# A change to a kernel

A Trainium2 kernel in raw Bass. Each change is traced through the code before it is run; then its result is given, and at the end why.

## The inputs

From the reference program:

~~~python
D_MODEL = 1024
BATCH = 1
SEQ = 512
DEPTH = 1
HEAD_DIM = 64
A_Q_HEADS = 8
A_KV_HEADS = 2
A_WINDOW = 128
B_GROUPS = ((128, 1), (512, 4), (2048, 16))
B_HEADS_PER_GROUP = 8
A_WIDTH = A_Q_HEADS * HEAD_DIM
B_WIDTH = B_HEADS_PER_GROUP * HEAD_DIM
N_BRANCHES = 2
N_BUCKETS = 32
MAX_DISTANCE = 1024
REL_HEADS = A_Q_HEADS + len(B_GROUPS) * B_HEADS_PER_GROUP
PROJ_SIZES = (A_WIDTH, A_KV_HEADS * HEAD_DIM, A_KV_HEADS * HEAD_DIM,
              len(B_GROUPS) * B_WIDTH, len(B_GROUPS) * B_WIDTH, len(B_GROUPS) * B_WIDTH,
              A_WIDTH, B_WIDTH, N_BRANCHES * D_MODEL)
IN_WIDTH = sum(PROJ_SIZES)
EPS = 1e-6
NEG_INF = -1e30
DEPTH_2 = 2
D_MIX = D_MODEL
A_HEADS = 4
A_WIDTH_2 = A_HEADS * HEAD_DIM
A_CHUNK = 128
B_HEADS = 8
B_DK = 64
B_DV = 64
B_WIDTH_2 = B_HEADS * B_DV
B_CONV = 4
B_CHUNK = 64
C_HEADS = 4
C_DK = 32
C_DV = 64
C_KEY = C_HEADS * C_DK
C_WIDTH = C_HEADS * C_DV
C_RANK = 16
C_TAU = 16.0
C_CHUNK = 64
D_FF = 2816
EPS_2 = 1e-5
def setup_inputs(seed=0):
    out = dict(first_inputs(seed))
    for name, value in second_inputs(seed + 1).items():
        if name != "x":
            out[name + "_2"] = value
    return out
def setup_inputs(seed=0):
    import zlib
    import numpy as np
    out = dict(_drawn_inputs(seed))
    spreads = {}
    factors = {'norm_gain': 8.0,
     'q_norm_a': 8.0,
     'k_norm_a': 8.0,
     'q_norm_b': 8.0,
     'k_norm_b': 8.0,
     'sink_a': 8.0,
     'b_merge': 8.0,
     'sgu_ln_g_2': 8.0,
     'sgu_ln_b_2': 58.326,
     'sgu_b_2': 3.52,
     'gdn_norm_g_2': 2.719,
     'gla_gate_up_2': 3.661,
     'gla_gate_b_2': 8.0,
     'gla_norm_g_2': 5.053}
    for name, (base, spread) in spreads.items():
        noise = np.random.default_rng([zlib.crc32(name.encode()), seed]).standard_normal(out[name].shape)
        drawn = base * np.exp(spread * noise) if base else spread * noise
        out[name] = jnp.asarray(drawn.astype(out[name].dtype))
    for name, factor in factors.items():
        out[name] = (out[name] * factor).astype(out[name].dtype)
    return out
~~~

## The kernel

This version passes the check below. Parts that the changes do not touch are left out, as marked.

~~~python
from contextlib import ExitStack
from itertools import chain
import numpy as np
import concourse.bass as bass
from concourse import mybir
F32 = mybir.dt.float32
F32R = mybir.dt.float32r
ALU = mybir.AluOpType
ACT = mybir.ActivationFunctionType
AXX = mybir.AxisListType.X
P = 128
TOK = 512
# ... lines 13 to 20 left out
CH = 64
NCH = TOK // CH
PAIRS = 4
# ... lines 24 to 70 left out
def slots():
    steps = [(6, 7), (8, 9), (10, 11)] + [(12 + 3 * i, 13 + 3 * i, 14 + 3 * i) for i in range(13)]
    share, last = {}, {0: -5, 1: -5, 2: -4, 3: -3, 4: -2, 5: -1}
    for n, tiles in enumerate(steps):
# ... lines 75 to 77 left out
        for j, w in size:
            u = 8 * n + min(7, int(8 * (at + w / 2) / total))
            share[u] = share.get(u, 0) + 1
            last[j] = u
# ... lines 82 to 84 left out
    last[TILES - 1] = UNITS + 2
    return share, last
# ... lines 87 to 111 left out
def const_columns():
# ... lines 113 to 126 left out
    put("upper64", i <= j)
# ... lines 128 to 145 left out
CONST_AT, CONSTS = const_columns()
NC = CONSTS.shape[1]
# ... lines 148 to 152 left out
PAIR_DVE = 9
SIGNALS = {
# ... lines 155 to 167 left out
    "first_params_in": "first block's parameters",
# ... lines 169 to 178 left out
    "ln_shift": "the mean of the first four tiles",
# ... lines 180 to 185 left out
    "half_hi": "ScalarE has rounded the first half of the chunk after a norm",
# ... lines 187 to 194 left out
    "conv_first": "first tap (ScalarE)",
# ... lines 196 to 206 left out
    "gla_half": "TensorE: scores, then outputs of the first two heads",
# ... lines 208 to 245 left out
    "tile_done": "the first tile of a chunk of the first block is in PSUM",
# ... lines 247 to 256 left out
    "stat_pad": "columns behind the last group's maxima and sums are set",
# ... lines 258 to 265 left out
    "merge_gate": "sigmoid of a chunk's first tile",
# ... lines 267 to 271 left out
    "pair_turned": "the first step's entries transposed in PSUM",
    "pair_dve": "VectorE's steps",
    "pair_act": "ScalarE's",
    "pair_pool": "GpSimd's",
# ... lines 276 to 278 left out
    "level_x": "X = (L masked) T in PSUM",
# ... lines 280 to 282 left out
    "level_l": "masked L",
# ... lines 284 to 294 left out
def program(nc, stream, pk, sg, consts, bias_consts, rel, p1, x_in, out):
    with ExitStack() as ctx:
# ... lines 297 to 318 left out
        const = sb("cst", 196, [P, NC])
# ... lines 320 to 324 left out
        pT = sb("pT", 136, [P, PAIRS, NCH, CH])
        LT = sb("LT", 144, [P, PAIRS, NCH, CH])
        Tm = sb("Tm", 152, [P, PAIRS, NCH, CH])
        TT = sb("TT", 160, [P, PAIRS, NCH, CH])
        tmp = sb("tmp", 168, [P, 6, TOK])
# ... lines 330 to 361 left out
        ps = nc.alloc_psum_tensor("ps", [P, 8, TOK], F32)
# ... lines 363 to 365 left out
        nwT, u_own = Tm, LT
# ... lines 367 to 401 left out
        def C(name):
            a, w = CONST_AT[name]
            return const[:, a:a + w]
        sel = C("sel").rearrange("p (a b) -> p a b", a=PAIRS)
        seln = C("seln").rearrange("p (a b) -> p a b", a=2)
        head_mean2 = C("head_mean").rearrange("p (b i) -> p b i", b=2)[:, :, 0]
        def bc(v, n=NCH):
            return v.unsqueeze(1).to_broadcast([P, n, v.shape[1]])
        def col(v):
            return v.unsqueeze(2).to_broadcast([P, v.shape[1], CH])
        def chunks(v):
            return v.rearrange("p (c t) -> p c t", t=CH)
# ... lines 414 to 437 left out
        def norm_columns(l, pe, g, tiles, bank, src):
            for t in range(tiles):
                pe.wait_ge(s["head_square"], l * NORMED + FIRST[g] + t + 1)
                for m in range(4):
                    c = 16 * g + 8 * t + 2 * m
                    mm = nc.tensor.matmul(ps[:, bank, c:c + 2], tmp[:, src + t, m * P:(m + 1) * P], head_mean2, start=True, stop=True)
            mm.then_inc(s["head_ms"], 1)
        def norm_spread(l, pe, g, t, bank):
            pe.wait_ge(s["head_rstd"], l * GROUPS + g + 1)
            for m in range(4):
                for b in range(2):
                    c = 16 * g + 8 * t + 2 * m + b
                    mm = nc.tensor.matmul(ps[64 * b:64 * b + 64, bank, m * P:(m + 1) * P], ncol[:, 1, c:c + 1].to_broadcast([P, 64]), C("ident"), start=True, stop=True)
            mm.then_inc(s["head_spread"], 1)
        def norm_rows(l, pe, g):
            pe.wait_ge(s["head_square"], l * NORMED + FIRST[g] + 4)
            for a, m in enumerate(ROW_SLOTS):
                mm = nc.tensor.matmul(ps[32 * a:32 * a + 32, 5, :], C("head_rows"), tmp[:, m, :], start=True, stop=True)
            mm.then_inc(s["head_ms"], 1)
        def row_spread(l, pe, g, a, bank):
            nc.tensor.matmul(ps[:, bank, :], sel[32 * a:32 * a + 8, 0, :], tmp[32 * a:32 * a + 8, 0, :], start=True, stop=True).then_inc(s["head_spread"], 1)
        def row_roots(l, act, g):
            act.wait_ge(s["head_ms"], l * GROUPS + g + 1)
            nc.scalar.activation(tmp[:, 0, :], ps[:, 5, :], ACT.Sqrt, scale=64.0, bias=eps_col("eps_l2")).then_inc(s["head_std"], 1)
        def row_reciprocals(l, dve, g):
            dve.wait_ge(s["head_std"], l * GROUPS + g + 1)
            nc.vector.reciprocal(tmp[:, 0, :], tmp[:, 0, :]).then_inc(s["head_rstd"], 1)
        def norm_squares(l, act, g, tiles, dst):
            if g:
                act.wait_ge(s["head_ms"], l * GROUPS + g)
            for t, tile in enumerate(tiles):
                nc.scalar.activation(tmp[:, dst + t, :], tile, ACT.Square).then_inc(s["head_square"], 1)
# ... lines 470 to 485 left out
        def between(l, pe, j, q):
# ... lines 487 to 502 left out
            if at in ((7, 2), (7, 3)):
                pe.wait_ge(*((s["gla_dve"], l * 16 + 6) if q == 2 else (s["gla_half"], l * 2 + 1)))
                for c in range(NCH):
                    for h in (0, 1) if q == 2 else (2, 3):
                        a = 256 * (h // 2) + c // 2 * CH
                        mm = te.matmul(ps[64 * (c % 2):64 * (c % 2) + 64, 6 + h % 2, a:a + CH], tmp[32 * h:32 * h + 32, 1, c * CH:(c + 1) * CH],
# ... lines 509 to 519 left out
            if at == (8, 2):
                pe.wait_ge(s["gla_dve"], l * 16 + 7)
                pe.sem_inc(s["apart_pe"], 1)
                for t in range(4):
                    mm = te.transpose(ps[:, 5, t * P:(t + 1) * P], cqk[:, 1, t * P:(t + 1) * P], C("ident"))
# ... lines 525 to 585 left out
        def in_products_act(l, act, round_chunk):
            ac = nc.scalar
            into = {IN_AU: (au, ACT.Gelu_apprx_tanh), IN_AV: (av, ACT.Gelu_apprx_tanh), IN_CR: (cr, ACT.Silu)}
            for j in range(IN_Z):
# ... lines 590 to 607 left out
                if j == IN_CR:
                    act.wait_ge(s["gla_dve"], l * 16 + 3)
                    ac.activation(tmp[:, 0, :], bcum[:, :], ACT.Exp, scale=1 / 16).then_inc(s["gla_gate_act"], 1)
                    ac.activation(tmp[:, 1, :], bcum[:, :], ACT.Exp, scale=-1 / 16).then_inc(s["gla_gate_act"], 1)
                    ac.activation(gtA[:, :], chunks(bcum[:, :])[:, :, 63], ACT.Exp, scale=1 / 16).then_inc(s["gla_gate_act"], 1)
                    act.wait_ge(s["gla_dve"], l * 16 + 4)
                    ac.activation(tmp[:, 2, :], tmp[:, 2, :], ACT.Exp, scale=1 / 16).then_inc(s["gla_gate_act"], 1)
# ... lines 615 to 637 left out
        def gates_act(l, act):
# ... lines 639 to 642 left out
            ac.activation(tmp[32:40, 3, :], rows[32:40, :], ACT.Abs, bias=params[32:40, PK_DT:PK_DT + 1]).then_inc(s["gate_act"], 1)
# ... lines 644 to 646 left out
            ac.activation(tmp[32:40, 3, :], tmp[32:40, 3, :], ACT.Exp, scale=-1.0).then_inc(s["gate_act"], 1)
# ... lines 648 to 651 left out
            ac.activation(tmp[32:40, 3, :], tmp[32:40, 3, :], ACT.Ln, bias=1.0).then_inc(s["gate_act"], 1)
            ac.activation(decay_sum[0:8, :], rows[0:8, :], ACT.Sigmoid).then_inc(s["gate_act"], 1)
        def in_products_dve(l, dve, rest_chunk):
            ve = nc.vector
            a0 = l * 16
            for j in range(IN_Z):
# ... lines 658 to 705 left out
                if c == 1:
                    dve.wait_ge(s["gla_pe"], l * 4 + 1)
                    up4 = C("upper64").unsqueeze(1).to_broadcast([P, 4, CH])
# ... lines 709 to 721 left out
        def gates_dve(l, dve):
# ... lines 723 to 729 left out
            ve.tensor_tensor_scan(bcum[:, :], C("keep"), la[:, :], 0.0, ALU.mult, ALU.add).then_inc(s["gla_dve"], 1)
            dve.wait_ge(s["gla_dve"], a0 + 3)
            ve.tensor_tensor(chunks(tmp[:, 2, :]), chunks(bcum[:, :])[:, :, 63].unsqueeze(2).to_broadcast([P, NCH, CH]), chunks(bcum[:, :]),
# ... lines 733 to 736 left out
            ve.tensor_tensor(rows[32:40, :], rows[32:40, :], tmp[32:40, 3, :], ALU.add).then_inc(s["gate_dve"], 1)
# ... lines 738 to 740 left out
            ve.tensor_tensor_scan(decay_sum[32:40, :], C("keep")[32:40, :], rows[32:40, :], 0.0, ALU.mult, ALU.add).then_inc(s["gate_dve"], 1)
        def decayed_qk(l, dve):
# ... lines 743 to 745 left out
            ve.scalar_tensor_tensor(out=cqk[:, 0, :], in0=cqk[:, 0, :], scalar=32.0 ** -0.5, in1=tmp[:, 0, :], op0=ALU.mult, op1=ALU.mult).then_inc(s["gla_dve"], 1)
            ve.tensor_tensor(tmp[:, 1, :], tmp[:, 1, :], cqk[:, 1, :], ALU.mult).then_inc(s["gla_dve"], 1)
            dve.wait_ge(s["gla_gate_act"], l * 7 + 7)
            dve.wait_ge(s["gla_dve"], a0 + 6)
            ve.tensor_tensor(cqk[:, 1, :], cqk[:, 1, :], tmp[:, 2, :], ALU.mult).then_inc(s["gla_dve"], 1)
# ... lines 751 to 787 left out
                dve.wait_ge(s["gla_dve"], a0 + 9 + c)
            ve.memset(exp_a[0:1, 1:2], 0.0).then_inc(s["gla_dve"], 1)
        TURNED = (3, 0, 0, 1)
        V_BANK = (1, 1, 2, 3)
        K_BANK = (5, 4, 6, 7)
        def mixer_pe(l, pe, chunk_q, out_early):
            te = nc.tensor
            d0 = l * PAIR_DVE * PAIRS
            def pair(pr):
                if pr:
                    pe.wait_ge(s["pair_dve"], d0 + (pr - 1) * PAIR_DVE + 5)
                else:
                    pe.wait_ge(s["head_normed"], l * NORMED + 8)
                pe.sem_inc(s["apart_pe"], 1)
                for c in range(NCH):
                    for b in (0, 64):
                        te.matmul(ps[b:b + 64, 4, c * CH:(c + 1) * CH], kT[b:b + 64, pr, c * CH:(c + 1) * CH],
                                  qT[b:b + 64, pr, c * CH:(c + 1) * CH], start=True, stop=True)
                if pr:
                    pe.wait_ge(s["pair_act"], l * 8 + pr * 2 - 1)
                    pe.wait_ge(s["pair_dve"], d0 + (pr - 1) * PAIR_DVE + 7)
                else:
                    pe.wait_ge(s["head_normed"], l * NORMED + 10)
                    pe.wait_ge(s["head_std"], l * GROUPS + 3)
                    pe.sem_inc(s["apart_pe"], 1)
                te.matmul(ps[:, 5, :], sel[32:40, pr, :], decay_sum[32:40, :], start=True, stop=True)
                te.matmul(ps[:, 6, :], sel[0:8, pr, :], decay_sum[0:8, :], start=True, stop=True)
                for c in range(NCH):
                    for b in (0, 64):
                        mm = te.matmul(ps[b:b + 64, 7, c * CH:(c + 1) * CH], kT[b:b + 64, pr, c * CH:(c + 1) * CH],
                                       kT[b:b + 64, pr, c * CH:(c + 1) * CH], start=True, stop=True)
                mm.then_inc(s["pair_ps"], 1)
            def turned(pr):
                pe.wait_ge(s["pair_dve"], d0 + pr * PAIR_DVE + 8)
                pe.sem_inc(s["apart_pe"], 1)
                for c in range(NCH):
                    for b in (0, 64):
                        mm = te.matmul(ps[b:b + 64, TURNED[pr], c * CH:(c + 1) * CH], tmp[b:b + 64, 4 + pr % 2, c * CH:(c + 1) * CH],
                                       C("eye64")[b:b + 64, :], start=True, stop=True)
                mm.then_inc(s["pair_turned"], 1)
            def by_token(src, pr, bank):
                for c in range(NCH):
                    for b in (0, 64):
                        mm = te.matmul(ps[b:b + 64, bank, c * CH:(c + 1) * CH], src[b:b + 64, pr, c * CH:(c + 1) * CH],
                                       C("eye64")[b:b + 64, :], start=True, stop=True)
                mm.then_inc(s["by_token_ps"], 1)
            def first_t_done(pr):
                pe.wait_ge(s["pair_dve"], d0 + (pr + 1) * PAIR_DVE + 3)
            def z_tile(j, t):
                if t == 0:
                    pe.wait_ge(evac[j % 2], n_evac(l, j % 2, OFF_IN) + j // 2)
                chunk_q(l, OFF_IN, j, j % 2, lambda q: between(l, pe, j, q), tiles=(t,))
            z_tile(IN_Z, 0)
            pair(0)
            z_tile(IN_Z, 1)
            pair(1)
            pe.wait_ge(evac[1], n_evac(l, 1, OFF_IN) + IN_Z // 2)
            turned(0)
            z_tile(IN_Z + 1, 0)
            pair(2)
            pe.wait_ge(evac[0], n_evac(l, 0, OFF_IN) + IN_Z // 2 + 1)
            turned(1)
            pe.wait_ge(s["conv_silu"], l * 6 + 6)
            pe.sem_inc(s["apart_pe"], 1)
            by_token(vT, 0, V_BANK[0])
            first_t_done(0)
            z_tile(IN_Z + 1, 1)
            pair(3)
            first_t_done(1)
            turned(2)
            pe.wait_ge(s["by_token_sb"], l * 8 + 1)
            pe.sem_inc(s["apart_pe"], 1)
            by_token(vT, 1, V_BANK[1])
            pe.wait_ge(evac[1], n_evac(l, 1, OFF_IN) + IN_Z // 2 + 1)
            pe.sem_inc(s["apart_pe"], 1)
            for pr in (2, 3):
                by_token(vT, pr, V_BANK[pr])
            for pr, ready in ((0, (s["pair_act"], l * 8 + 7)), (1, (s["pair_dve"], d0 + 3 * PAIR_DVE + 5)), (2, (s["pair_dve"], d0 + 3 * PAIR_DVE + 6)), (3, (s["pair_dve"], d0 + 3 * PAIR_DVE + 7))):
                pe.wait_ge(*ready)
                pe.sem_inc(s["apart_pe"], 1)
# ... lines 868 to 878 stand in the diff
                    for c in range(NCH):
                        for b in (0, 64):
                            mm = te.matmul(ps[b:b + 64, pr, c * CH:(c + 1) * CH], tmp[b:b + 64, pr, c * CH:(c + 1) * CH],
# ... lines 882 to 887 stand in the diff
                    pe.wait_ge(s["level_t"], l * LV_DVE + lev * 8 + (pr + 7 if last and pr >= 2 else 2 * pr + 6))
                    pe.sem_inc(s["apart_pe"], 1)
                    for a, (lt, rt) in enumerate(((TT, Xb), (Xb, TT))):
                        if a or not last:
                            for c in range(NCH):
                                for b in (0, 64):
# ... lines 894 to 900 stand in the diff
            pe.wait_ge(s["factored"], (l + 1) * 3 * PAIRS)
            pe.sem_inc(s["apart_pe"], 1)
            for pr in range(PAIRS):
                for c in range(NCH):
                    for b in (0, 64):
                        mm = te.matmul(ps[b:b + 64, pr, c * CH:(c + 1) * CH], bk[b:b + 64, pr, c, :], TT[b:b + 64, pr, c, :], start=True, stop=True)
                mm.then_inc(s["wu_ps"], 1)
            for pr in range(PAIRS):
                for c in range(NCH):
                    for b in (0, 64):
                        mm = te.matmul(ps[b:b + 64, 4 + pr, c * CH:(c + 1) * CH], TT[b:b + 64, pr, c, :], vN[b:b + 64, pr, c, :], start=True, stop=True)
                mm.then_inc(s["wu_ps"], 1)
            pe.wait_ge(s["w_sb"], l * 4 + 4)
            HEADS = [(pr, b) for pr in range(PAIRS) for b in (0, 64)]
            for c in range(NCH):
                st = state[:, c % 2]
                pe.wait_ge(s["rec_state"], l * 9 + c + 1)
                pe.sem_inc(s["apart_pe"], 1)
                for pr, b in HEADS:
                    mm = te.matmul(ps[b:b + 64, 0, pr * CH:(pr + 1) * CH], nwT[b:b + 64, pr, c, :], st[b:b + 64, pr, :], start=True, stop=True)
                mm.then_inc(s["rec_u"], 1)
                if c >= 2:
                    pe.wait_ge(s["rec_out_sb"], l * 8 + c - 1)
                    pe.sem_inc(s["apart_pe"], 1)
                out_at = [ps[b:b + 64, 1 + c % 2, pr * CH:(pr + 1) * CH] for pr, b in HEADS]
                for dst, (pr, b) in zip(out_at, HEADS):
                    te.matmul(dst, st[b:b + 64, pr, :], qT[b:b + 64, pr, c * CH:(c + 1) * CH], start=(pr == 0), stop=False)
                next(out_early)
                pe.wait_ge(s["rec_unew"], l * 8 + c + 1)
                pe.sem_inc(s["apart_pe"], 1)
                for pr, b in HEADS:
                    mm = te.matmul(ps[b:b + 64, 3, pr * CH:(pr + 1) * CH], kN[b:b + 64, pr, c, :], unew[b:b + 64, pr, :], start=True, stop=True)
                mm.then_inc(s["rec_increment"], 1)
                for dst, (pr, b) in zip(out_at, HEADS):
                    mm = te.matmul(dst, unew[b:b + 64, pr, :], pT[b:b + 64, pr, c, :], start=False, stop=(pr == PAIRS - 1))
                mm.then_inc(s["rec_out"], 1)
                next(out_early)
        def mixer_act(l, act, round_chunk):
            ac = nc.scalar
            d0 = l * PAIR_DVE * PAIRS
            n = c_no(l, OFF_IN)
            def pair(pr):
                late = pr > 0
                act.wait_ge(s["pair_dve"], d0 + pr * PAIR_DVE - late + 2)
                ac.activation(tmp[:, 1, :], ps[:, 5, :], ACT.Exp).then_inc(s["pair_act"], 1)
                act.wait_ge(s["pair_dve"], d0 + pr * PAIR_DVE - late + 3)
                ac.activation(tmp[:, 2, :], tmp[:, 2, :], ACT.Exp).then_inc(s["pair_act"], 1)
            def gate(j):
                p = j % 2
                act.wait_ge(s["chunk_used"], n + j + 1)
                ac.activation(zs[:, 2 * p:2 * p + 2, :], ps[:, 2 * p:2 * p + 2, :], ACT.Silu).then_inc(evac[p], 1)
            def by_token(dst, pr, m, bank):
                act.wait_ge(s["by_token_ps"], l * 8 + m + 1)
                ac.activation(dst[:, pr], chunks(ps[:, bank, :]), ACT.Copy).then_inc(s["by_token_sb"], 1)
            pair(0)
            gate(IN_Z)
            round_chunk(n + IN_Z + 2, 0)
            pair(1)
            pair(2)
            by_token(vN, 0, 0, V_BANK[0])
            gate(IN_Z + 1)
            pair(3)
            mix_hi(l, act, ((0, au[:, 0, :], "spatial_done", 1), (1, au[:, 1, :], "spatial_done", 2), (6, cr[:, 0, :], "gla_done", 1), (7, cr[:, 1, :], "gla_done", 2)))
            for pr in range(1, PAIRS):
                by_token(vN, pr, pr, V_BANK[pr])
            for pr in range(PAIRS):
                act.wait_ge(s["mixed_lo"], l * 8 + pr + 1)
                by_token(kN, pr, 4 + pr, K_BANK[pr])
            act.wait_ge(s["pair_dve"], d0 + PAIR_DVE * PAIRS)
            ac.activation(gtot[:, :, :], glast[:, :, :], ACT.Exp).then_inc(s["factor_act"], 1)
            ac.activation(egN[:, :, :], gN[:, :, :], ACT.Exp).then_inc(s["factor_act"], 1)
            act.wait_ge(s["factor_dve"], l * 2 + 1)
            ac.activation(kdN[:, :, :], kdN[:, :, :], ACT.Exp).then_inc(s["factor_act"], 1)
            round_chunk(n + IN_Z + 3, 1)
            with act.Fori(0, 5) as lev:
                for pr in range(PAIRS):
                    act.wait_ge(s["level_x"], l * 20 + lev * 4 + pr + 5)
                    act.wait_ge(s["level_tx"], l * 20 + lev * 4 + pr + 1)
                    ac.activation(Xb[:, pr, :, :], chunks(ps[:, pr, :]), ACT.Copy).then_inc(s["level_x_sb"], 1)
            for pr in range(PAIRS):
                act.wait_ge(s["wu_ps"], l * 8 + pr + 1)
                ac.activation(nwT[:, pr, :, :], chunks(ps[:, pr, :]), ACT.Copy, scale=-1.0).then_inc(s["w_sb"], 1)
            for c in range(NCH):
                act.wait_ge(s["rec_out"], l * 8 + c + 1)
                ac.activation(oT[:, :, c * CH:(c + 1) * CH], ps[:, 1 + c % 2, 0:256].rearrange("p (a t) -> p a t", t=CH), ACT.Copy).then_inc(s["rec_out_sb"], 1)
            act.wait_ge(s["rec_out_sb"], l * 8 + 8)
            act.wait_ge(s["rec_state"], l * 9 + 9)
            norm_squares(l, act, 3, [oT[:, pr, :] for pr in range(PAIRS)], 1)
            norm_roots(l, act, 3, 4, 2, 1.0, eps_col("eps2"))
            mix_hi(l, act, [(2 + pr, oT[:, pr, :], "delta_done", pr + 1) for pr in range(PAIRS)])
        def mix_hi(l, act, tiles):
            act.wait_ge(s["chunk_used"], c_no(l, OFF_OUT))
            for k, src, name, n in tiles:
                act.wait_ge(s[name], l * {"spatial_done": 2, "delta_done": 4, "gla_done": 2}[name] + n)
                nc.scalar.activation(xh[:, k, :], src, ACT.Copy).then_inc(s["mixed_hi"], 1)
        def mix_rest(l, pool, tiles, n0):
            for m, (k, src) in enumerate(tiles):
                pool.wait_ge(s["mixed_hi"], l * 8 + n0 + m + 1)
                nc.gpsimd.tensor_tensor(xl[:, k, :], src, xh[:, k, :].bitcast(F32), ALU.subtract).then_inc(s["mixed_lo"], 1)
        def mixer_pool(l, pool):
            gp = nc.gpsimd
            for j in range(IN_Z):
                rest(pool, c_no(l, OFF_IN) + j + 2, j % 2)
                if j == 2:
                    pool.wait_ge(s["spatial_params_in"], l * 16 + 16)
                    gp.tensor_tensor(sgw, sgw, C("upper128").unsqueeze(1).to_broadcast([P, 4, P]), ALU.mult).then_inc(s["spatial_pool"], 1)
                if j == 6:
                    pool.wait_ge(s["spatial_dve"], l * 16 + 13)
                    gp.tensor_tensor(av[:, :, :], av[:, :, :], sgp[:, SG_G:SG_G + 256].unsqueeze(1).to_broadcast([P, 4, 256]), ALU.mult).then_inc(s["spatial_pool"], 1)
                    pool.wait_ge(s["spatial_pool"], l * 3 + 2)
                    gp.tensor_tensor(av[:, :, :], av[:, :, :], sgp[:, SG_B:SG_B + 256].unsqueeze(1).to_broadcast([P, 4, 256]), ALU.add).then_inc(s["spatial_pool"], 1)
            for pr in range(PAIRS):
# ... lines 1013 to 1022 stand in the diff
                    pool.wait_ge(s["level_x"], l * 20 + lev * 4 + pr + 1)
                    pool.sem_inc(s["apart_pool"], 1)
                    gp.tensor_tensor(chunks(tmp[:, pr, :]), LT[:, pr], bc(const[:, lev * 64 + a0:lev * 64 + a0 + 64]), ALU.mult).then_inc(s["level_l"], 1)
# ... lines 1026 to 1033 stand in the diff
                gp.tensor_tensor(bk[:, lev], kN[:, lev], by_token(bgN, lev), ALU.mult).then_inc(s["factored"], 1)
                gp.tensor_tensor(vN[:, lev], vN[:, lev], by_token(bN, lev), ALU.mult).then_inc(s["factored"], 1)
                pool.wait_ge(s["factored"], l * 3 * PAIRS + 3 * lev + 2)
                gp.tensor_tensor(kN[:, lev], kN[:, lev], by_token(kdN, lev), ALU.mult).then_inc(s["factored"], 1)
            masks(PAIRS)
            for j in (IN_Z, IN_Z + 1):
                rest(pool, c_no(l, OFF_IN) + j + 2, j % 2)
            mix_rest(l, pool, [(2 + pr, oT[:, pr, :]) for pr in range(PAIRS)], 4)
        def mixer_dve(l, dve):
            ve = nc.vector
            d0 = l * PAIR_DVE * PAIRS
            def first_t(pr):
                dve.wait_ge(s["pair_turned"], l * 4 + pr + 1)
                ve.tensor_tensor(Tm[:, pr], bc(C("eye64")), chunks(ps[:, TURNED[pr], :]), ALU.subtract).then_inc(s["pair_dve"], 1)
            for pr in range(PAIRS):
                late = pr > 0
                e0 = d0 + pr * PAIR_DVE - late
                a1 = l * 8 + pr * 2
                R, bR, kk, qk = (chunks(ps[:, m, :]) for m in (5, 6, 7, 4))
                def done(n):
                    dve.wait_ge(s["pair_dve"], e0 + n)
                dve.wait_ge(s["pair_ps"], l * 4 + pr + 1)
                ve.tensor_tensor(chunks(tmp[:, 0, :]), R, col(gN[:, :, pr]), ALU.subtract).then_inc(s["pair_dve"], 1)
                ve.tensor_copy(glast[:, :, pr], R[:, :, 63]).then_inc(s["pair_dve"], 1)
                done(1)
                if pr:
                    dve.wait_ge(s["pair_act"], a1)
                ve.tensor_scalar(tmp[:, 2, :], tmp[:, 0, :], 0.0, None, ALU.min).then_inc(s["pair_dve"], 1)
                if pr:
                    first_t(pr - 1)
                dve.wait_ge(s["pair_act"], a1 + 1)
                ve.tensor_tensor(qT[:, pr, :], qT[:, pr, :], tmp[:, 1, :], ALU.mult).then_inc(s["pair_dve"], 1)
                dve.wait_ge(s["pair_act"], a1 + 2)
                ve.tensor_tensor(pT[:, pr], qk, chunks(tmp[:, 2, :]), ALU.mult).then_inc(s["pair_dve"], 1)
                ve.tensor_tensor(chunks(tmp[:, 3, :]), chunks(tmp[:, 2, :]), bR, ALU.mult).then_inc(s["pair_dve"], 1)
                done(6 + late)
                ve.tensor_tensor(LT[:, pr], chunks(tmp[:, 3, :]), kk, ALU.mult).then_inc(s["pair_dve"], 1)
                done(7 + late)
                if pr >= 2:
                    dve.wait_ge(s["pair_pool"], (l * PAIRS + pr) * 2 - 2)
                ve.tensor_tensor(chunks(tmp[:, 4 + pr % 2, :]), LT[:, pr], bc(C("upT1")), ALU.mult).then_inc(s["pair_dve"], 1)
                if pr == 0:
# ... lines 1076 to 1082 stand in the diff
            dve.wait_ge(s["factor_act"], l * 3 + 2)
            ve.tensor_tensor(bgN[:, :, :], bN[:, :, :], egN[:, :, :], ALU.mult).then_inc(s["factor_dve"], 1)
            def level(lev, last):
                for pr in range(PAIRS):
                    dve.wait_ge(s["level_tx"], l * 20 + lev * 4 + pr + 5)
                    for a, M in enumerate((Tm, TT)):
                        if a or not last:
                            ve.tensor_tensor(M[:, pr], M[:, pr], chunks(ps[:, 4 + 2 * (pr % 2) + a, :]), ALU.subtract).then_inc(s["level_t"], 1)
            with dve.Fori(0, 4) as lev:
                level(lev, False)
            level(4, True)
            for pr in range(PAIRS):
                dve.wait_ge(s["wu_ps"], l * 8 + 4 + pr + 1)
                ve.tensor_copy(u_own[:, pr, :, :], chunks(ps[:, 4 + pr, :])).then_inc(s["u_sb"], 1)
            dve.wait_ge(s["u_sb"], l * 4 + 4)
            for c in range(NCH):
                dve.wait_ge(s["rec_u"], l * 8 + c + 1)
                if c:
                    dve.wait_ge(s["rec_out"], l * 8 + c)
                ve.tensor_tensor(unew[:, :, :], u_own[:, :, c, :], ps[:, 0, 0:256].rearrange("p (a t) -> p a t", t=CH), ALU.add).then_inc(s["rec_unew"], 1)
                dve.wait_ge(s["rec_state"], l * 9 + c + 1)
                if c:
                    dve.wait_ge(s["rec_decayed"], l * 8 + c)
                ve.tensor_tensor(tmp[:, 0, 0:256].rearrange("p (a t) -> p a t", t=CH), state[:, c % 2], gtot[:, c, :].unsqueeze(2).to_broadcast([P, PAIRS, CH]),
                                 ALU.mult).then_inc(s["rec_decayed"], 1)
                dve.wait_ge(s["rec_decayed"], l * 8 + c + 1)
                dve.wait_ge(s["rec_increment"], l * 8 + c + 1)
                ve.tensor_tensor(state[:, (c + 1) % 2], tmp[:, 0, 0:256].rearrange("p (a t) -> p a t", t=CH), ps[:, 3, 0:256].rearrange("p (a t) -> p a t", t=CH),
                                 ALU.add).then_inc(s["rec_state"], 1)
            norm_reciprocals(l, dve, 3, 4)
            for pr in range(PAIRS):
                norm_apply(l, dve, 3, pr, oT[:, pr, :], params[:, PK_GN:PK_GN + 1], 1)
                dve.wait_ge(s["head_normed"], l * NORMED + 10 + pr + 1)
                ve.tensor_tensor(oT[:, pr, :], oT[:, pr, :], zs[:, pr, :], ALU.mult).then_inc(s["delta_done"], 1)
        def view(v, r):
            return v.rearrange("p (l r) -> p r l", r=r)
        def own(v, r):
            return v.rearrange("p (r l) -> p r l", r=r)
        def tiled(v, r):
            return view(v, r) if r == 4 else v.rearrange("p (a l) -> p a l", l=P)
        def back(v):
            return v.rearrange("p (a l) -> p a l", l=P)[:, :, ::-1]
        def gate_tile(i):
            return zg[:, i, :] if i < 6 else zg_far[:, i - 6, :]
        def unit(u):
            n, h, i = u // 8, 2 * (u // 8 % 4) + u % 2, u % 8 // 2
            return n, ORDER[n // 4], h, i
        def key_tiles(g, i):
            return [j for j in (i - 1, i, i + 1) if 0 <= j < 4] if WIDE[g] else [i]
        def norm_bank(m):
            return 2 + m % 2 if m < 2 else 2
        def probs_bank(v):
            return (6, 3)[v % 2]
        def bias_of(g, h, i):
            if not WIDE[g]:
                return (bias_near, bias_far)[g == 3][:, h, :]
            a = P if i == 0 else 0
            return bias_wide[:, h, a:a + P * len(key_tiles(g, i))]
        def rest(pool, n, p):
            pool.wait_ge(s["chunk_hi"], n + 1)
            pool.wait_ge(s["chunk_lo"], n)
            nc.gpsimd.tensor_tensor(wl[:, p, :], raw[:, p, :], wh[:, p, :].bitcast(F32), ALU.subtract).then_inc(s["chunk_lo"], 1)
        def block1_pool(pool):
            gp = nc.gpsimd
            pool.dma_start(rel_table[0:32, :], rel).then_inc(s["rel_in"], 16)
            pool.dma_start(params1[:, :], p1).then_inc(s["first_params_in"], 16)
            for k in range(KT):
                pool.wait_ge(s["h_tile_hi"], k + 1)
                gp.tensor_tensor(xl[:, k, :], h_new[:, k % 4, :], xh[:, k, :].bitcast(F32), ALU.subtract).then_inc(s["h_tile_lo"], 1)
            pool.wait_ge(s["bias_row"], 2)
            for o in range(2):
                pool.dma_start(bias_dram[2 * o:2 * o + 2].rearrange("g h r -> (g h) r"), bias_rows[0:16, o, :]).then_inc(s["bias_dram"], 16)
            pool.wait_ge(s["bias_dram"], 32)
            def toeplitz(g, dst, m):
                src = bass.AP(bias_dram_t, g * 8 * 512, [[1, P], [512, 8], [1, m]])
                return pool.dma_start(dst[:, :, 0:m], src)
            toeplitz(0, bias_wide, 384).then_inc(s["bias_wide"], 16)
            toeplitz(2, bias_near, P).then_inc(s["bias_near"], 16)
            toeplitz(3, bias_far, P).then_inc(s["bias_far"], 16)
            for n in range(2, MERGE0 + 2):
# ... lines 1163 to 1166 left out
            for pr in range(PAIRS):
                pool.wait_ge(s["y_weighted"], 4 * pr + 4)
                gp.tensor_tensor(group_out[:, 1, pr, :], group_out[:, 1, pr, :], group_out[:, 2, pr, :], ALU.add).then_inc(s["y_sum"], 1)
                pool.wait_ge(s["y_sum"], 2 * pr + 1)
                gp.tensor_tensor(group_out[:, 1, pr, :], group_out[:, 1, pr, :], group_out[:, 3, pr, :], ALU.add).then_inc(s["y_sum"], 1)
                for b in range(2):
                    k = 2 * pr + b
                    pool.wait_ge(s["y_hi"], k + 1)
                    gp.tensor_tensor(yl[:, 4 * b + pr, :], group_out[:, b, pr, :], yh[:, 4 * b + pr, :].bitcast(F32), ALU.subtract).then_inc(s["y_lo"], 1)
            for f in range(4):
                pool.wait_ge(s["merge_hi"], f + 1)
                gp.tensor_tensor(merge_l[:, 2 * f:2 * f + 2, :], merge[:, 4, :, :], merge_h[:, 2 * f:2 * f + 2, :].bitcast(F32), ALU.subtract).then_inc(s["merge_lo"], 1)
            for k in range(KT):
                pool.wait_ge(s["x1_hi"], k + 1)
                gp.tensor_tensor(xl[:, k, :], x[:, k, :], xh[:, k, :].bitcast(F32), ALU.subtract).then_inc(s["x_parts"], 1)
# ... lines 1182 to 1296 left out
        def block1_dve(dve, rest_chunk):
# ... lines 1298 to 1319 left out
            def normed(m):
                kind, a = tile_kind(QK[m])
                first = a < 4
# ... lines 1323 to 1325 left out
                if kind == "q":
                    f = cols[:, 3:4] if first else cols[:, 4:5]
                else:
                    f = params1[:, P1_QN + 1:P1_QN + 2] if first else params1[:, P1_QN + 3:P1_QN + 4]
# ... lines 1330 to 1434 left out
        def block1_pe(pe):
# ... lines 1436 to 1444 left out
            for t in range(4):
                mm = te.matmul(ps[:, 7, t * P:(t + 1) * P], rms[:, 1, t:t + 1].to_broadcast([P, P]), C("ident"), start=True, stop=True)
# ... lines 1447 to 1505 left out
            def head_mean(m):
# ... lines 1507 to 1509 left out
                te.matmul(ps[:, norm_bank(m), :], C("head_mean"), bsq[:, m % 2, :], start=True, stop=True).then_inc(s["qk_ms"], 1)
            def statistics():
# ... lines 1512 to 1516 left out
                for kind, src in enumerate((maxima, sums_of)):
                    for g in range(4):
                        for i in range(4):
                            dst = ps[32 * i:32 * i + 32, 4 + kind, g * P:(g + 1) * P]
                            if VIEW[g] == 1:
                                c = 32 * g + 8 * i
                                mm = te.matmul(dst, src[:, c:c + 32], C("flip"), start=True, stop=True)
                            else:
                                for r in range(4):
                                    c = 32 * g + 8 * r
                                    mm = te.matmul(dst.rearrange("p (l r) -> p r l", r=4)[:, r], src[:, c:c + 32], C("flip")[:, 32 * i:32 * i + 32], start=True, stop=True)
# ... lines 1528 to 1538 left out
            for q in range(SLOTS + 2):
# ... lines 1540 to 1557 left out
                if 1 <= q < SLOTS + 1:
# ... lines 1559 to 1561 left out
                    for v in two:
# ... lines 1563 to 1566 left out
                        for a in range(len(key_tiles(g, i))):
                            mm = te.transpose(ps[:, probs_bank(v), a * P:(a + 1) * P], probs[:, v % 3, a * P:(a + 1) * P], C("ident"))
# ... lines 1569 to 1641 left out
        def _(sp):
            for m in range(4):
                sp.dma_start(x[:, 2 * m:2 * m + 2, :], x_in[:, 2 * m:2 * m + 2, :]).then_inc(s[f"x_in{m}"], 16)
            sp.dma_start(const[:, :], consts).then_inc(s["consts_in"], 16)
# ... lines 1646 to 1648 left out
            with sp.Fori(1, N_CHUNKS // 2) as i:
# ... lines 1650 to 1658 left out
        def _(pool):
            gp = nc.gpsimd
            def hidden_rest(l, w, i):
                n = l * 22 + w * 11 + i + 1
                pool.wait_ge(s["hidden_hi"], n)
                gp.tensor_tensor(hl[:, bass.ds(i * 2, 2), :], hidden[:, :, :], hh[:, bass.ds(i * 2, 2), :].bitcast(F32), ALU.subtract).then_inc(s["hidden_lo"], 1)
            def down_rests(l, off):
                with pool.Fori(0, KT - 1) as f:
# ... lines 1667 to 1671 left out
            with pool.Fori(0, LAYERS) as l:
                pool.wait_ge(s["x_parts"], l * 24 + 8)
                pool.dma_start(params[:, :], pk[bass.ds(l, 1)].rearrange("a p n -> (a p) n")).then_inc(s["layer_params_in"], 16)
                with pool.Fori(0, UP // 2) as i:
# ... lines 1676 to 1682 left out
                with pool.Fori(0, UP // 2) as i:
# ... lines 1684 to 1687 left out
        def _(act):
# ... lines 1689 to 1732 left out
            def down(l, w, off):
                def evicted(k):
                    act.wait_ge(evac[1], n_evac(l, 1, off) + k + 1)
                with act.Fori(0, 5) as f:
# ... lines 1737 to 1752 left out
            with act.Fori(0, LAYERS) as l:
                act.wait_ge(s["layer_params_in"], l * 16 + 16)
                with act.Fori(0, UP // 2) as i:
# ... lines 1756 to 1777 left out
                with act.Fori(0, UP // 2) as i:
# ... lines 1779 to 1781 left out
        def _(dve):
# ... lines 1783 to 1811 left out
            def down(l, w, off):
                with dve.Fori(0, 2) as i:
# ... lines 1814 to 1836 left out
            def norm(l, w, last):
# ... lines 1838 to 1851 left out
                rest_half(last, 0)
# ... lines 1853 to 1860 left out
                dve.wait_ge(s["chunk_lo"], last)
                rest_half(last, 1)
# ... lines 1863 to 1881 left out
            with dve.Fori(0, LAYERS) as l:
                dve.wait_ge(s["chunk_lo"], c_no(l, OFF_UP1) + 2)
                dve.sem_inc(s["apart_dve"], 1)
                with dve.Fori(0, UP // 2) as i:
# ... lines 1886 to 1926 left out
                with dve.Fori(0, UP // 2) as i:
# ... lines 1928 to 1933 left out
        def _(pe):
# ... lines 1935 to 1993 left out
            def down(l, w, off):
                with pe.Fori(0, 2) as i:
# ... lines 1996 to 2011 left out
            def shift(l, w):
                pe.wait_ge(s["z_sum"], z_no(l, w) + 5)
                te.matmul(shift_ps, C("feat_mean"), zacc[:, :], start=True, stop=True).then_inc(s["ln_shift"], 1)
            def by_token(m, v, first, last):
                for t in range(4):
                    mm = te.matmul(col_ps[:, 4 * m + t:4 * m + t + 1], v[:, t * P:(t + 1) * P], C("feat_mean")[:, 0:1], start=first and m == 0 and t == 0, stop=last and m == 1 and t == 3)
# ... lines 2018 to 2023 left out
            def busy(n):
                for _ in range(n):
                    te.matmul(shift_ps[:, 0:P], C("ident"), C("feat_mean"), start=True, stop=True)
# ... lines 2027 to 2037 left out
            def norm(l, w):
# ... lines 2039 to 2045 left out
                for m, dst, name, ready in ((0, mean_ps, "ln_mean", 1), (3, rstd_ps, "ln_rstd", 4)):
                    pe.wait_ge(s["ln_column"], n * 4 + ready)
                    for t in range(4):
                        mm = te.matmul(dst[:, t * P:(t + 1) * P], lncol[:, m, t:t + 1].to_broadcast([P, P]), C("ident"), start=True, stop=True)
# ... lines 2050 to 2072 left out
            pe.sem_inc(s["level_x"], 4)
            pe.sem_inc(s["level_tx"], 4)
            block1_pe(pe)
            with pe.Fori(0, LAYERS) as l:
                first_two(l, OFF_UP1, normed(l, 0))
                with pe.Fori(1, UP // 2) as i:
# ... lines 2079 to 2139 left out
                with pe.Fori(1, UP // 2) as i:
# ... lines 2141 to 2245 left out
~~~

## The check

Each version is built for the chip and then run in the instruction-level simulator with its race detector on. The run must end, and the outputs must be finite and agree with the reference within bounds. A version can fail by a data race, a semaphore race, a deadlock, NaN or inf, wrong values, a read of memory that it has not written, or a refusal by the build. The simulator fills memory that was never written with NaN and refuses most reads of bytes that still belong to an earlier tile. The race detector takes semaphore waits and drains, with what follows from them, as order. Queue order serves between TensorE's matmuls and transposes, except in the row-tile case below; on another engine it does not order a compute instruction's write after an earlier compute instruction's read, whatever the distance. It also counts as data races, when nothing orders them, two engines on one PSUM bank and 32-partition quadrant, reads included; two matmuls from different row tiles of one tiling mode into one bank and quadrant; and two Pool instructions in which different Q7 cores both read or both write the same 16 partitions, the cores being counted from each operand's start partition. A wait on an engine's compute instruction covers its earlier compute instructions. Most reads of SBUF or PSUM bytes last written under another tensor's name are refused, padding included.

## Change 1, to the kernel above

~~~diff
--- before.py
+++ after.py
@@ -868,11 +868,13 @@
                 by_token(kT, pr, K_BANK[pr])
             pe.wait_ge(s["by_token_sb"], l * 8 + 2)
             turned(3)
-            pe.wait_ge(s["pair_dve"], d0 + PAIR_DVE * PAIRS)
+            pe.wait_ge(s["pair_dve"], d0 + PAIR_DVE * PAIRS - 1)
             pe.wait_ge(s["by_token_sb"], l * 8 + 4)
             pe.sem_inc(s["apart_pe"], 1)
-            def level(lev, last):
+            def level(lev, last, first=False):
                 for pr in range(PAIRS):
+                    if first and pr == 1:
+                        pe.wait_ge(s["pair_dve"], d0 + PAIR_DVE * PAIRS)
                     pe.wait_ge(s["level_l"], l * 20 + lev * 4 + pr + 1)
                     pe.wait_ge(s["level_t"], l * LV_DVE + lev * 8 + 2 * pr + 1)
                     pe.sem_inc(s["apart_pe"], 1)
@@ -882,6 +884,8 @@
                                            Tm[b:b + 64, pr, c, :], start=True, stop=True)
                     mm.then_inc(s["level_x"], 1)
                 for pr in range(PAIRS):
+                    if first and pr == 3:
+                        pe.wait_ge(s["pair_pool"], l * 2 * PAIRS + 7)
                     if pr < 2:
                         pe.wait_ge(s["by_token_sb"], l * 8 + 6 + 2 * pr)
                     pe.wait_ge(s["level_x_sb"], l * 20 + lev * 4 + pr + 1)
@@ -894,7 +898,8 @@
                                     mm = te.matmul(ps[b:b + 64, 4 + 2 * (pr % 2) + a, c * CH:(c + 1) * CH], lt[b:b + 64, pr, c, :],
                                                    rt[b:b + 64, pr, c, :], start=True, stop=True)
                     mm.then_inc(s["level_tx"], 1)
-            with pe.Fori(0, 4) as lev:
+            level(0, False, True)
+            with pe.Fori(1, 4) as lev:
                 level(lev, False)
             level(4, True)
             pe.wait_ge(s["level_t"], l * LV_DVE + 8 + LV_DVE)
@@ -1013,10 +1018,13 @@
                 d0 = l * PAIR_DVE * PAIRS + pr * PAIR_DVE
                 if pr == 3:
                     mix_rest(l, pool, ((0, au[:, 0, :]), (1, au[:, 1, :]), (6, cr[:, 0, :]), (7, cr[:, 1, :])), 0)
-                pool.wait_ge(s["pair_dve"], d0 + 5)
-                gp.tensor_tensor(pT[:, pr], pT[:, pr], bc(C("upper64")), ALU.mult).then_inc(s["pair_pool"], 1)
+                if pr < 3:
+                    pool.wait_ge(s["pair_dve"], d0 + 5)
+                    gp.tensor_tensor(pT[:, pr], pT[:, pr], bc(C("upper64")), ALU.mult).then_inc(s["pair_pool"], 1)
                 pool.wait_ge(s["pair_dve"], d0 + 8)
                 gp.tensor_tensor(TT[:, pr], bc(C("eye64")), chunks(tmp[:, 4 + pr % 2, :]), ALU.subtract).then_inc(s["pair_pool"], 1)
+                if pr == 3:
+                    gp.tensor_tensor(pT[:, pr], pT[:, pr], bc(C("upper64")), ALU.mult).then_inc(s["pair_pool"], 1)
             a0 = CONST_AT["upT2"][0]
             def masks(lev):
                 for pr in range(PAIRS):
@@ -1026,8 +1034,9 @@
             def by_token(v, pr):
                 return v[:, :, pr].unsqueeze(2).to_broadcast([P, NCH, CH])
             for lev in range(PAIRS):
-                masks(lev)
-                if lev == 0:
+                if lev:
+                    masks(lev)
+                else:
                     pool.wait_ge(s["by_token_sb"], l * 8 + 8)
                     pool.wait_ge(s["factor_dve"], l * 2 + 2)
                     pool.wait_ge(s["factor_act"], l * 3 + 3)
@@ -1076,7 +1085,15 @@
                     dve.wait_ge(s["head_normed"], l * NORMED + 10)
                     for a in range(2):
                         ve.tensor_tensor(cr[:, a, :], cr[:, a, :], oA[:, a, :], ALU.mult).then_inc(s["gla_done"], 1)
+            first = CONST_AT["upT2"][0]
+            def mask(pr):
+                dve.wait_ge(s["level_x"], l * 20 + pr + 1)
+                ve.tensor_tensor(chunks(tmp[:, pr, :]), LT[:, pr], bc(const[:, first:first + 64]), ALU.mult).then_inc(s["level_l"], 1)
+            mask(0)
+            mask(1)
             first_t(PAIRS - 1)
+            mask(2)
+            mask(3)
             ve.memset(state[:, 0], 0.0).then_inc(s["rec_state"], 1)
             k0 = l * 2
             ve.tensor_tensor(kdN[:, :, :], glast[:, :, :], gN[:, :, :], ALU.subtract).then_inc(s["factor_dve"], 1)
~~~

### Trace

Step 1. Hunks in order.
- PE start of level 0: the `pair_dve` wait drops from d0+36 to d0+35. `level` gains `first`, with a `pair_dve` d0+36 wait ahead of pr 1's X product (banks 0..3, `tmp`, `Tm`).
- PE second half: a new `pair_pool` wait, l*8+7, ahead of pr 3 (`TT`, banks 4..7).
- PE loop: level 0 is peeled and `Fori(1, 4)` follows.
- Pool: for pr 3, `TT` comes before the `pT` mask, and the d0+5 wait goes.
- Pool: `masks(0)` is removed.
- DVE: four level-0 masks write `tmp[:, 0..3]` and increment `level_l`, two before and two after `first_t(3)`.

Step 2. `pair_dve` numbering. pr 0 has sub, glast, min, qT, pT, tmp3, LT and turned mask, which is 8 increments. Each later pr adds a `first_t`, making 9. So pr 1 is 9..17, pr 2 is 18..26 and pr 3 is 27..35: sub 27, glast 28, min 29, first_t(2) 30, qT 31, pT 32, tmp3 33, LT 34, turned mask 35. The final `first_t(3)` is 36. Hence d0+35 covers everything but `first_t(3)`.

Step 3. Does X of pair 0 start too early? It reads `tmp[:, 0]` and `Tm[:, 0]` and writes bank 0. `Tm[:, 0]` comes from first_t(0), below 35. Bank 0 was last read by first_t(2), since TURNED[2] is 0, and that is increment 30. `tmp[:, 0]` is behind `level_l` >= l*20+1. Meanwhile first_t(3) reads bank 1, a different bank. pr 1 overwrites bank 1 only after the wait for 36, and pr 3's `Tm[:, 3]` is behind the same wait. Banks 2 and 3 held vN for pairs 2 and 3, and `by_token_sb` >= l*8+4 still stands. No conflict there.

Step 4. DVE masks: `ve.tensor_tensor(chunks(tmp[:, pr, :]), LT[:, pr], bc(...))`. DVE queue order does not order a write after an earlier read, so each slot needs a wait. Before instruction 35 DVE executes `done(7+late)`, which is 26+8 = 34. That covers min's read of tmp0 (29), qT's of tmp1 (31), the reads of tmp2 (32, 33) and LT's read of tmp3 (34). It also gives visibility of `LT[:, 3]`. Instruction 35 writes tmp5, which is disjoint. ACT's writes of tmp1 and tmp2 were waited for through `pair_act` a1+2. Pool reads only tmp4 and tmp5. So all four slots are free.

Operands: both inputs are in SBUF from partition 0, as is the output, so the Vector engine's rule on two inputs in different quadrants is met. The constant columns `first:first + 64` equal Pool's former slice at lev 0.

Step 5. Can the DVE wait on `level_x` >= l*20+pr+1 stall? For l=0 the values are 1..4, and `pe.sem_inc(s["level_x"], 4)` supplies them. For l=1 they are 21..24, and the preceding layer left 4+20 = 24. It passes at once.

Step 6. `level_l` now has two incrementing engines. DVE gives 1..4, Pool 5..20. Could Pool's `masks(1)` increment before DVE's mask(1), letting PE's wait for 2 pass on the wrong increment? `masks(1)` pr 0 needs only `level_x` >= 5, which PE signals after mask(0), so this alone would be open. But Pool's lev 0 branch runs first and waits `factor_dve` >= l*2+2. DVE's first `factor_dve` increment is `kdN`, placed after mask(3), and the second is `bgN`, later still. A wait on an engine's compute instruction covers its earlier compute instructions, so all four DVE increments precede Pool's first. Across layers, PE consumes 20 before `wu_ps`, and DVE waits on `wu_ps` and on the recurrence before layer 1's mask(0). The suspicion dies at the `factor_dve` wait.

Step 7. `TT` ordering. Formerly Pool's `level_l` implied that all `TT` writes were done; now DVE gives that signal. PE's second half reads `TT[:, pr]`.
- TT(0) is `pair_pool` 2. DVE pr 2 waits (l*4+2)*2-2 = l*8+2.
- TT(1) is 4. DVE pr 3 waits l*8+4. Both therefore precede `pair_dve` 35.
- TT(2) is 6, and no printed `pair_pool` wait covers it before pr 3. PE, however, waits `by_token_sb` >= l*8+6 at pr 0 and >= l*8+8 at pr 1. ACT's kN copies wait `mixed_lo` >= l*8+pr+1, and those increments come from Pool's `mix_rest` at pr == 3, behind TT(2) on Pool. A wait covers the earlier ones, so TT(2) is ordered.
- TT(3): Pool's increments are now 1,2 / 3,4 / 5,6 / TT 7, pT 8, so l*8+7 is exactly TT(3).
DVE's in-place subtraction from `TT[:, pr]` follows PE through `level_tx`.

Step 8. The late `pT` mask. Pool's TT(3) waits `pair_dve` d0+27+8 = 35, which covers pT's write at 32, so the removed d0+5 wait is subsumed. The reader is PE's recurrence, after `factored` >= (l+1)*12; those increments are Pool instructions queued after this mask. The `pT` product is therefore never read unmasked. Pool's successive instructions all start at partition 0, so each core keeps its own partitions.

Step 9. Lost transitive order for ACT's `Xb` write. Where `Xb` lies is in left-out lines. ACT reaches its level loop after waiting `pair_dve` d0+36 and `mixed_lo` up to 4, so only Pool's TT(3) and pT(3) are newly unordered with it. Those touch tmp5, `TT`, `pT` and constants. `TT` is live beside `Xb`, both being operands of one product, and `pT` stays live into the recurrence, so `Xb` cannot usefully share with either.

Step 10. Pool's `masks(1)` overwrites `tmp[:, pr]` after `level_x` >= l*20+pr+5, that is after PE has read level 0's copy, and PE itself followed DVE's write. `LT` is only read by both engines, until `u_own` after `wu_ps`.

Step 11. Deadlock. PE's wait for 36 needs `pair_turned` l*4+4, and turned(3) is earlier on PE. `level_l` 3 and 4 follow first_t(3) on DVE with satisfied waits. `pair_pool` 7 needs 35 and Pool's `mix_rest`; that needs ACT's `mix_hi`, which stands before ACT's level loop. ACT's loop needs 36 and `factor_dve` 1, neither behind PE's second half. No cycle forms.

Step 12. Loop bounds. Five ACT levels are written `Fori(0, 5)` and the former PE loop was `Fori(0, 4)` plus `level(4, True)`, so the end is exclusive and `Fori(1, 4)` gives 1, 2, 3. With the peeled level 0, `level_x` still rises by 20 per layer, as does `level_tx`.

Step 13. Weighing. No fault was found. The riskiest new access is PE's read of `TT[:, 2]`, ordered through `mixed_lo`, then ACT's kN copy, then `by_token_sb` >= l*8+6. Next is the shared `level_l`, closed by `pool.wait_ge(s["factor_dve"], l * 2 + 2)`. The forecast is a pass, with slight doubt from the unseen aliases.

Verdict before the run: it passes the check (chance of passing: 90 in 100).

### Result

The version passed the check. It also gave the right result on a Trainium2 chip.

## Why change 1 passed

A near version failed with a data race:

~~~text
PsumBankConflict: PSUM bank conflict (core 0): PE WRITE(ps) and the earlier DVE READ(ps) both use PSUM bank 1, partitions 0-31, and nothing orders them: the earlier instruction is DVE instruction #795 and engine PE is only synchronized with DVE instructions through #794.
Prior Instruction I-4628 : DVE TensorTensor wait:S[pair_turned]>=R[DVE_tmp_4583] out=[dt.float32@Tm_71_set+1536:[[2048, 128], [1, 512]]] in=[dt.float32@cst_64_set+384:[[2216, 128], [0, 8], [1, 64]], dt.float32@ps_set+512:[[4096, 128], [1, 512]]] op=AluOpType.subtract  update:S[pair_dve]++1
[cut]
~~~

From that version to this one:

~~~diff
--- before.py
+++ after.py
@@ -874,5 +874,5 @@
             def level(lev, last, first=False):
                 for pr in range(PAIRS):
-                    if first and pr == 3:
+                    if first and pr == 1:
                         pe.wait_ge(s["pair_dve"], d0 + PAIR_DVE * PAIRS)
                     pe.wait_ge(s["level_l"], l * 20 + lev * 4 + pr + 1)
~~~

The easiest place to break is PSUM bank 1. `TURNED = (3, 0, 0, 1)` makes `first_t(3)` on VectorE read bank 1, and PE's level-0 X product for `pr` 1 writes that same bank. Change 1 lowers PE's opening wait to `d0 + PAIR_DVE * PAIRS - 1`, that is d0+35, while `first_t(3)` is increment 36.

The line that keeps order is `if first and pr == 1:` with its wait for `pair_dve` d0+36. Pair 0 writes bank 0, so it may go ahead.

The near version had that wait at `pr == 3`. Its message names PE WRITE and DVE READ on bank 1; the printed DVE instruction writes `Tm_71_set+1536`, which is 3 × 512, so pair 3, and reads `ps_set+512`, bank 1. PE was synchronized only through #794. That is likely `mask(1)`, which stands just before `first_t(PAIRS - 1)` and gives the `level_l` count of 2 that PE awaits for `pr` 1.

The deciding rule, from the message and the Trainium skill's PSUM page: two engines must not use one bank and quadrant unless ordered. Other new orders also close: `TT(3)` by `pair_pool` l*8+7, and `level_l`'s two producers by `factor_dve` l*2+2.

The trace in hindsight. Step 3 decided it: it put `first_t(3)` on bank 1 and tied PE's overwrite to the wait for 36, the very line whose later position failed in the near version. Step 13 ranked `TT[:, 2]` as riskiest, though the near run shows bank 1 was the access that broke.

The recounts agree: `pair_dve` 27 to 36, `pair_pool` 7 for TT(3), Pool's `level_l` 5 to 20, and `factored` 12 per layer.

Step 9 rested on left-out lines, since the place of `Xb` is not printed; it also listed tmp5 without closing it. The pass settles that doubt for the checker. The chip run shows only a right result.

To carry over. When a wait on a shared counter is lowered so that part of a loop may start early, list which PSUM bank each increment no longer awaited reads, and check that the full wait returns before the first trip that writes that bank.
